# A change to a kernel

A Trainium2 kernel in Tile. Each change is traced through the code before it is run; then its result is given, and at the end why.

## The inputs

From the reference program:

~~~python
D_MODEL = 1024
BATCH = 1
SEQ = 512
DEPTH = 1
GRID_W = 64
CTX_LEN = 256
N_Q_HEADS = 8
N_KV_HEADS = 2
HEAD_DIM = 64
GROUP = N_Q_HEADS // N_KV_HEADS
ATTN_DIM = N_Q_HEADS * HEAD_DIM
KV_DIM = N_KV_HEADS * HEAD_DIM
CONV_DIM = D_MODEL - ATTN_DIM
MIX_DIM = ATTN_DIM + CONV_DIM
CONV_K = 3
OFF_K = ATTN_DIM
OFF_V = OFF_K + KV_DIM
OFF_B = OFF_V + KV_DIM
OFF_C = OFF_B + CONV_DIM
OFF_U = OFF_C + CONV_DIM
MIX_IN_DIM = OFF_U + CONV_DIM
D_FF = 2816
N_MOD = 9
ROPE_THETA = 10000.0
Q_BLOCK = 128
ATTN_SCALE = HEAD_DIM ** -0.5
EPS = 1e-6
CHUNK = 64
N_META = 16
DN_HEADS = 8
DN_DK = 128
DN_DV = 256
DN_CONV = 4
DN_QK = DN_HEADS * DN_DK
DN_V = DN_HEADS * DN_DV
SB_HEADS = 8
SB_DH = 128
SB_W = SB_HEADS * SB_DH
SB_BLOCK = 128
D_FF_2 = -(-8 * D_MODEL // (3 * 256)) * 256
PROJ_WIDTH = 2 * DN_QK + 2 * DN_V + 2 * DN_HEADS + 3 * SB_W + 2 * D_MODEL
RMS_EPS = 1e-6
L2_EPS = 1e-6
_drawn_inputs = setup_inputs
def setup_inputs(seed=0):
    out = dict(first_inputs(seed))
    for name, value in second_inputs(seed + 1).items():
        if name != "x":
            out[name + "_2"] = value
    return out
def setup_inputs(seed=0):
    import zlib
    import numpy as np
    out = dict(_drawn_inputs(seed))
    spreads = {}
    factors = {'norm_ffn1': 5.793,
     'q_norm': 8.0,
     'k_norm': 8.0,
     'attn_out_norm': 4.316,
     'conv_out_norm': 4.358,
     'norm_ffn2': 6.478,
     'norm_mix_gain_2': 4.062,
     'dn_out_norm_gain_2': 8.0,
     'sb_q_norm_gain_2': 27.492,
     'sb_k_norm_gain_2': 26.957,
     'norm_ffn_gain_2': 12.953}
    for name, (base, spread) in spreads.items():
        noise = np.random.default_rng([zlib.crc32(name.encode()), seed]).standard_normal(out[name].shape)
        drawn = base * np.exp(spread * noise) if base else spread * noise
        out[name] = __import__('jax').numpy.asarray(drawn.astype(out[name].dtype))
    for name, factor in factors.items():
        out[name] = (out[name] * factor).astype(out[name].dtype)
    return out
~~~

## The kernel

This version passes the check below. Parts that the changes do not touch are left out, as marked.

~~~python
import heapq
import itertools
from contextlib import ExitStack
import numpy as np
import concourse.bass as bass
import concourse.tile as tile
from concourse import mybir
F32 = mybir.dt.float32
F32R = mybir.dt.float32r
I32 = mybir.dt.int32
AF = mybir.ActivationFunctionType
ALU = mybir.AluOpType
AX = mybir.AxisListType
PSUM = bass.MemoryType.PSUM
P = 128
D = 1024
KD = 8
S = 512
C = 256
NM = 16
T = S + NM
NF = 22
# ... lines 23 to 103 left out
INS = ["xt", "ctxt", "metat", "vec", "cst", "rope", "eye", "wada", "w1i", "w1o", "wmi", "wmo", "w2i", "w2o",
       "win", "wab", "wbd", "wbs", "wo", "w3i", "w3o"]
class K:
# ... lines 107 to 112 left out
        self.V, self.A, self.T = tc.nc.vector, tc.nc.scalar, tc.nc.tensor
# ... lines 114 to 125 left out
    def tt(self, out, a, b, op):
        return self.V.tensor_tensor(out=out, in0=a, in1=b, op=op)
    def stt(self, out, a, s, b, op0, op1):
        return self.V.scalar_tensor_tensor(out=out, in0=a, scalar=s, in1=b, op0=op0, op1=op1)
# ... lines 130 to 133 left out
    def act(self, out, a, func, bias=0.0, scale=1.0, **kw):
        return self.A.activation(out=out, in_=a, func=func, bias=bias, scale=scale, **kw)
    def split(self, h, l, src):
        self.act(h, src, AF.Copy)
        self.tt(l, src, h.bitcast(F32), ALU.subtract)
    def wload(self, ap, n, pre=None):
        raw = self.perm.tile([P, 1024], F32, name="raw", tag="raw", bufs=3)
        if pre is not None:
            pre(raw)
        else:
            dst = raw[:, :n]
            if len(ap.shape) == 3 and ap.shape[1] * ap.shape[2] == n:
                dst = dst.rearrange("p (a b) -> p a b", b=ap.shape[2])
            self.nc.sync.dma_start(dst, ap)
        wh = self.perm.tile([P, 1024], F32R, name="wh", tag="wh", bufs=self.NW)
        wl = self.perm.tile([P, 1024], F32R, name="wl", tag="wl", bufs=self.NW)
        self.split(wh[:, :n], wl[:, :n], raw[:, :n])
        return wh, wl
    def run(self, jobs, bg=None, ahead=1, hold=()):
        loaded = {}
        def load(i):
            if i < len(jobs) and i not in loaded:
                with ExitStack() as es:
                    if i in hold:
                        for ins in self.last_r:
                            es.enter_context(self.tc.issue_after(ins.ins))
                    loaded[i] = [self.wload(*l) for l in jobs[i][0]]
        for i in range(len(jobs)):
            for j in range(i, i + ahead + 1):
                load(j)
            jobs[i][1](loaded.pop(i))
            if bg:
                bg(i)
    def mm3(self, out, w, y, start, stop):
        outs = out if isinstance(out, list) else [out]
        ys = y if isinstance(y, list) else [y]
        for i, (a, b) in enumerate(((0, 0), (0, 1), (1, 0))):
            for o, yy in zip(outs, ys):
                last = self.T.matmul(o, lhsT=w[a], rhs=yy[b], start=start and i == 0, stop=stop and i == 2)
        return last
    def later(self, steps, fn):
        heapq.heappush(self.events, (self.step + steps, next(self.order), fn))
    def tick(self, last):
        with self.tc.issue_after(last.ins):
# ... lines 178 to 182 left out
    def gemm(self, outs, ws, nk, ys, k0=0, start=True, stop=True):
        for k in range(nk):
            wh, wl = ws[k // 8]
            c = (k % 8) * P
            m = self.mm3(outs, (wh[:, c:c + P], wl[:, c:c + P]), ys(k0 + k), start and k == 0, stop and k == nk - 1)
# ... lines 188 to 190 left out
    def open_mm(self, bufs=2):
        self.es_mm.close()
        self.mmb = bufs
        self.pmm = self.es_mm.enter_context(self.tc.tile_pool(name="pmm", bufs=1, space=PSUM))
    def mmtile(self):
        return self.pmm.tile([P, 1024], F32, name="mm", tag="mm", bufs=self.mmb)
    def rsqrt(self, out, v, a):
        self.act(a, v, AF.Ln)
        self.act(out, a, AF.Exp, scale=-0.5)
        square = self.act(a, out, AF.Square)
        self.stt(v, v, -0.5, a, ALU.mult, ALU.mult)
        return square, self.stt(out, v, 1.5, out, ALU.add, ALU.mult)
    def rsqrt_small(self, out, v, a, b):
        self.ts(a.bitcast(I32), v.bitcast(I32), 1, ALU.logical_shift_right)
        self.ts(out.bitcast(I32), a.bitcast(I32), -1.0, ALU.mult, float(0x5F3759DF), ALU.add)
        for _ in range(3):
            self.tt(a, out, out, ALU.mult)
            self.stt(b, v, -0.5, a, ALU.mult, ALU.mult)
            self.stt(out, b, 1.5, out, ALU.add, ALU.mult)
    def pin(self, after):
        with self.tc.issue_after(after.ins):
            return self.A.preload_act_table_set(NEXP)
    def sq_add(self, f, src, lo, hi, pool, scale=1.0):
        if f == 0:
            self.act(self.acc[:, lo:hi], src, AF.Square, scale=scale)
        else:
            q = pool.tile([P, hi - lo], F32, name="sq", tag=f"sq{hi - lo}", bufs=2)
            self.act(q, src, AF.Square, scale=scale)
            self.tt(self.acc[:, lo:hi], self.acc[:, lo:hi], q, ALU.add)
    def r_from_acc(self, r, spans, pool, bank, n=D):
        v = pool.tile([P, 770], F32, name="rv", tag="tg", bufs=1 if pool.name == "m1" else 2)
        a = pool.tile([P, 770], F32, name="ra", tag="tu", bufs=2)
        for i, (ca, cr, k) in enumerate(spans):
            ps = bank()
            self.T.matmul(ps[:, :k], lhsT=self.cs("ones"), rhs=self.acc[:, ca:ca + k], start=True, stop=True)
            self.ts(v[:, cr:cr + k], ps[:, :k], 1.0 / n, ALU.mult, EPS, ALU.add)
            o = slice(cr, cr + k)
            self.last_r = self.rsqrt(r[:, o], v[:, o], a[:, o])
    def make_y(self, k, src, gain, dh, dl):
        self.act(dh, src, AF.Copy, scale=gain)
        self.stt(dl, src, gain, dh.bitcast(F32), ALU.mult, ALU.subtract)
    def ffn(self, kind, w_in, w_out, groups, pool, fin, bg=None, early=None, remade=None):
# ... lines 233 to 237 left out
        def ys(k):
            y, z = self.yh[k], self.yl[k]
            if kind == "A":
                return [(y[:, :512], z[:, :512]), (self.ych[k], self.ycl[k])]
            if kind == "B":
                return [(y[:, :256], z[:, :256]), (y[:, 256:514], z[:, 256:514])]
            return [(y[:, :512], z[:, :512])]
        def outs(ps):
            return {"A": [ps[:, :512], ps[:, 512:770]], "B": [ps[:, :256], ps[:, 512:770]], "C": [ps[:, :512]]}[kind]
        def scaled(ps, nm, more=False):
# ... lines 248 to 264 left out
        def gate2(f):
            def go(ws):
                ps = self.mmtile()
# ... lines 268 to 272 left out
        def up2(f, slot):
            def go(ws):
                ps = self.mmtile()
                self.gemm([ps[:, :512]], ws, KD, remade[1])
                t = pool.tile([P, wide], F32, name="tu", tag="tu", bufs=2)[:, :512]
                hh = pool.tile([P, n], F32R, name="hh", tag=f"hh{slot}")
                hl = pool.tile([P, n], F32R, name="hl", tag=f"hl{slot}")
                self.tt(t, ps[:, :512], gu.pop(f)[:, :512], ALU.mult)
                self.split(hh, hl, t)
                hid[f] = (hh, hl)
            return go
        def gate(f):
            def go(ws, ps=None):
                if ps is None:
                    ps = self.mmtile()
                    self.gemm(outs(ps), ws, KD, ys)
# ... lines 289 to 293 left out
        def up(f, slot):
            def go(ws, ps=None):
                if ps is None:
                    ps = self.mmtile()
                    self.gemm(outs(ps), ws, KD, ys)
                t = scaled(ps, "tu", ws is None)
                g = gu.pop(f)
                hh = pool.tile([P, n], F32R, name="hh", tag=f"hh{slot}")
                hl = pool.tile([P, n], F32R, name="hl", tag=f"hl{slot}")
                for c, o, w, b in parts:
                    if kind == "C":
                        self.tt(t[:, c:c + w], t[:, c:c + w], g[:, c:c + w], ALU.mult)
                    else:
                        self.stt(t[:, c:c + w], t[:, c:c + w], t[:, b:b + 1], g[:, c:c + w], ALU.add, ALU.mult)
                    self.split(hh[:, o:o + w], hl[:, o:o + w], t[:, c:c + w])
                hid[f] = (hh, hl)
            return go
        def out(grp, f, last):
            def go(ws):
                ps = self.mmtile()
                pieces = lambda k: [(hid[grp[k]][0][:, o:o + w], hid[grp[k]][1][:, o:o + w]) for o, _, w in halves]
                self.gemm([ps[:, c:c + w] for _, c, w in halves], ws, len(grp), pieces)
                fin(f, ps, last)
            return go
        jobs = []
        for gi, grp in enumerate(groups):
            for i, f in enumerate(grp):
                new = remade and len(jobs) >= remade[0]
                jobs.append(([(w_in[f], 1024)], (gate2 if new else gate)(f)))
                jobs.append(([(w_in[NF + f], 1024)], (up2 if new else up)(f, i)))
# ... lines 324 to 331 stand in the diff
        lo = [pool.tile([P, S], F32R, name=f"zl{k}", tag=f"zl{k}") for k in range(KD)]
        def one(k):
            t = pool.tile([P, S], F32, name="zt", tag="zt", bufs=2)
            self.tt(t, self.x[k], self.r[:, :S], ALU.mult)
            if shift is None:
                self.make_y(k, t, gain(k), hi[k], lo[k])
            else:
                self.ts(t, t, gain(k), ALU.mult, shift(k), ALU.add)
                self.split(hi[k], lo[k], t)
        def step(i):
            if 0 < i <= KD // 2:
                for k in (2 * i - 2, 2 * i - 1):
                    self.later(4 * (k % 2) + 1, lambda k=k: one(k))
        return step, lambda k: [(hi[k], lo[k])]
    def ada_dma(self, raw, m, k):
        return self.nc.sync.dma_start(raw, self.d["wada"][k * P:(k + 1) * P, m * D:(m + 1) * D])
    def ada_out(self, m, dst, src):
# ... lines 349 to 367 stand in the diff
                self.split(wh, wl, raws[h])
                for i, w in enumerate((wh, wl)):
                    self.T.matmul(ps[h][:4], lhsT=self.csr4[:, k, :], rhs=w, start=k == 0 and i == 0, stop=k == KD - 1 and i == 1)
            yield
# ... lines 372 to 378 stand in the diff
        for i, dst in enumerate((self.mx, self.mc)):
            self.ada_out(m, dst[:, m, :], t[:, :, i])
            self.tt(dst[:, m, :], dst[:, m, :], t[:, :, 2 + i], ALU.add)
    def ada_dve(self, m, pool, psum):
        n = 2 if m < 5 else 1
        acc = [pool.tile([P, 1024], F32, name="aacc", tag=f"aacc{i}", bufs=1) for i in range(n)]
        for k in range(KD):
            raw = pool.tile([P, 1024], F32, name="araw", tag="araw", bufs=2)
            self.ada_dma(raw, m, k)
            for i in range(n):
                c = self.csil[:, k, i:i + 1]
                if k == 0:
                    self.ts(acc[i], raw, c, ALU.mult)
                else:
                    self.stt(acc[i], raw, c, acc[i], ALU.mult, ALU.add)
            yield
        for i in range(n):
            dst = (self.mx, self.mc)[i]
            t = pool.tile([P, 1024], F32, name="atr", tag="araw", bufs=2)
# ... lines 398 to 404 stand in the diff
                self.tt(dst[sl, m, :], ps[sl, :32].rearrange("p (t q) -> p t q", q=4)[:, :, q],
                        self.vec("b_ada", m * 8, 8)[sl], ALU.add)
            yield
    def ffn1(self):
        tc, nc = self.tc, self.nc
        with ExitStack() as es:
            pool = es.enter_context(tc.tile_pool(name="f1", bufs=1, side="left", reuse_waits="tile"))
            psum = es.enter_context(tc.tile_pool(name="pf1", bufs=1, space=PSUM))
            self.ctx = [pool.tile([P, C], F32, name="ctx", tag=f"ctx{k}") for k in range(KD)]
            cs = pool.tile([P, 16], F32, name="cs")
            nc.sync.dma_start(self.vect, self.d["vec"])
            nc.sync.dma_start(self.cst[:, :P], self.d["cst"][:, :P])
            self.csil = pool.tile([P, 8, 2], F32, name="csil")
            cc = self.vec("c", 0, 16)
            self.pin(self.act(cs, cc, AF.Silu))
            self.V.tensor_copy(self.csil, cs.rearrange("p (c k) -> p k c", c=2))
            self.csr4 = pool.tile([P, 8, 4], F32R, name="csr4")
            self.split(self.csr4[:, :, :2], self.csr4[:, :, 2:], self.csil)
            def slots(k):
                wh = self.perm.tile([P, 1024], F32R, name="wh", tag="wh", bufs=self.NW)
                wl = self.perm.tile([P, 1024], F32R, name="wl", tag="wl", bufs=self.NW)
                return [(wh[:, h * 512:(h + 1) * 512], wl[:, h * 512:(h + 1) * 512]) for h in range(2)]
# ... lines 427 to 484 stand in the diff
                        for o, a, b, start, stop in pair if k == 0 else pair[::-1]:
                            self.T.matmul(o, lhsT=a, rhs=b, start=start, stop=stop)
                    post(None, p)
                for k in range(KD):
                    self.act(self.ych[k][:, :2], sh[:, k, 0].bitcast(F32), AF.Copy)
                    self.V.tensor_copy(self.ycl[k][:, :2], sh[:, k, 1].bitcast(F32))
                self.act(self.cstr[:, 0:P], self.cs("sl"), AF.Copy)
                self.act(self.cstr[:, P:2 * P], self.cs("ti"), AF.Copy)
                self.sel = pool.tile([P, P], F32, name="sel")
                nc.sync.dma_start(self.sel, self.d["cst"][:, NPERM + P:])
            g2 = pool.tile([P, 2, 8], F32, name="g2")
            g4 = pool.tile([P, 2, 8], F32, name="g4")
            def rest():
                for m in range(2, 9):
                    yield from self.ada_dve(m, pool, psum)
                    if m == 2:
                        self.ts(g2[:, 0], self.mx[:, 2, :], 0.5, ALU.mult)
                        self.ts(g2[:, 1], self.mc[:, 2, :], 0.5, ALU.mult)
                    if m == 4:
                        for i, mm in enumerate((self.mx, self.mc)):
# ... lines 505 to 511 stand in the diff
                self.stt(self.ctx[f], ps[:, 640:896], g2[:, 1, f:f + 1], self.ctx[f], ALU.mult, ALU.add)
                if last:
                    self.dump("x1", f, self.x[f])
                    self.dump("c1", f, self.ctx[f])
                    self.make_y(f, self.x[f], g4[:, 0, f:f + 1], self.yh[f][:, :512], self.yl[f][:, :512])
                    self.make_y(f, self.ctx[f], g4[:, 1, f:f + 1], self.ych[f][:, 2:], self.ycl[f][:, 2:])
                    for i, m in ((0, self.mx), (1, self.mc)):
                        self.split(self.ych[f][:, i:i + 1], self.ycl[f][:, i:i + 1], m[:, 3, f:f + 1])
                        self.V.tensor_copy(self.yh[f][:, 512:514], self.ych[f][:, 0:2].bitcast(F32))
                        self.V.tensor_copy(self.yl[f][:, 512:514], self.ycl[f][:, 0:2].bitcast(F32))
                    self.sq_add(f, self.x[f], 0, 512, pool)
                    self.sq_add(f, self.ctx[f], 512, 768, pool)
            self.ffn("A", self.d["w1i"], self.d["w1o"], [list(range(0, 8)), list(range(8, 15)), list(range(15, 22))],
# ... lines 525 to 530 stand in the diff
        W = self.d["wmi"]
        with ExitStack() as es:
            pool = es.enter_context(tc.tile_pool(name="m1", bufs=1, side="left", reuse_waits="tile"))
            es_p = es.enter_context(ExitStack())
            psum = es_p.enter_context(tc.tile_pool(name="pm1", bufs=1, space=PSUM))
            tg = "s"
            rope = pool.tile([P, 2 * S], F32, name="rope")
            nc.sync.dma_start(rope, self.d["rope"])
            cos, sin = rope[:, :S], rope[:, S:]
            blk = pool.tile([P, P], F32, name="blk")
            nc.sync.dma_start(blk, self.d["cst"][:, NPERM:NPERM + P])
            bank = lambda: psum.tile([P, 512], F32, name=tg, tag=tg, bufs=2)
            self.r_from_acc(r, [(0, 0, 512), (512, 514, 256)], pool, bank)
# ... lines 544 to 552 left out
            def ysA(k):
                return [(self.yh[k][:, :512], self.yl[k][:, :512]), (self.ych[k], self.ycl[k])]
            def ysB(k):
                y, z = self.yh[k], self.yl[k]
                return [(y[:, :256], z[:, :256]), (y[:, 256:514], z[:, 256:514])]
            def kv_in(ws):
                ps = self.mmtile()
# ... lines 560 to 566 left out
            def x_in(ws, out):
                ps = self.mmtile()
# ... lines 569 to 573 left out
            def head_norm(o, n, gain):
# ... lines 575 to 577 left out
                for c in range(0, n, 512):
                    w = min(512, n - c)
                    ps = bank()
# ... lines 581 to 584 left out
                self.stt(o, o, gain, q[:, :n], ALU.mult, ALU.mult)
# ... lines 586 to 591 left out
            def job_k(ws):
# ... lines 593 to 595 left out
                for g in range(2):
                    a, b = slice(64 * g, 64 * g + 64), slice(64 - 64 * g, 128 - 64 * g)
                    for dst in (a, b):
                        self.act(ksh[g][dst], o[a], AF.Copy)
                    for dst in (a, b):
                        self.tt(ksl[g][dst], o[a], ksh[g][a].bitcast(F32), ALU.subtract)
            def job_v(ws):
                o = kv_in(ws)
                for c0, n in ((0, 4), (4, 2)):
                    ps = psum.tile([P, 512], F32, name="pt", tag="t", bufs=2)
                    for c in range(n):
                        self.T.transpose(ps[:, c * P:(c + 1) * P], o[:, (c0 + c) * P:(c0 + c + 1) * P], self.cs("ident"))
                    src = ps[:, :n * P].rearrange("p (c g d) -> p c g d", c=n, g=2)
                    for g in range(2):
                        self.split(vs[:, c0:c0 + n, g, 0:64], vs[:, c0:c0 + n, g, 64:128], src[:, :, g, :])
            def job_q(j):
                def go(ws):
# ... lines 613 to 616 left out
                    for e in range(2):
                        a, b = slice(64 * e, 64 * e + 64), slice(64 - 64 * e, 128 - 64 * e)
                        t = qs[2 * j + e]
                        self.act(t[a], o[a], AF.Copy)
                        self.tt(t[b], o[a], t[a].bitcast(F32), ALU.subtract)
                return go
            jobs = [([(W[4], 1024)], job_k), ([(W[5], 1024)], job_v)]
            jobs += [([(W[j], 1024)], job_q(j)) for j in range(4)]
            self.run(jobs)
            yc.close()
            es_p.close()
            self.open_mm()
            psum = es_p.enter_context(tc.tile_pool(name="pm2", bufs=1, space=PSUM))
            tg, ns2 = "t", 1
            p2 = es.enter_context(tc.tile_pool(name="m2", bufs=1, side="right", reuse_waits="tile"))
            def unit(h, half):
                g, e, j = h // 4, h % 2, h // 2
                pr = []
                for qt in range(2):
                    q0 = (half * 2 + qt) * P
                    lq = qs[h][:, q0:q0 + P]
                    sx = psum.tile([P, 1024], F32, name="sx", tag="s2", bufs=ns2)
                    for i, kk in enumerate((ksh[g], ksl[g])):
# ... lines 640 to 645 left out
                    self.act(pt, sx[:, :768], AF.Exp, bias=st[:, 2:3], scale=0.125, accum_out=st[:, 3:4])
                    self.V.reciprocal(st[:, 6:7], st[:, 3:4])
                    self.act(pt, pt, AF.Copy, scale=st[:, 6:7])
                    pr.append(pt)
                    yield
                pp = []
                for c in range(3):
                    ps = psum.tile([P, 512], F32, name="pt", tag="t", bufs=2)
# ... lines 654 to 660 left out
                    pp.append((h_, l_))
                yield
                ps = psum.tile([P, 512], F32, name="pt", tag="t", bufs=2)
# ... lines 664 to 668 left out
                self.act(tmp[:64], ps[64:, :256], AF.Copy)
                self.tt(at[j][64 * e:64 * e + 64, half * 256:half * 256 + 256], ps[:64, :256], tmp[:64], ALU.add)
                if e == 1 and half == 1:
                    self.dump("a", j, at[j])
                    self.make_y(j, at[j], self.vec("attn_out_norm", j), qs[2 * j], qs[2 * j + 1])
                    self.sq_add(j, at[j], 512, 1024, p2)
                yield
            def attention():
                act = []
                todo = [(h, half) for h in range(8) for half in range(2)]
                while todo or act:
                    if todo and len(act) < 3:
                        act.append(unit(*todo.pop(0)))
                    for u in list(act):
                        if next(u, "end") == "end":
                            act.remove(u)
                        yield
            gen = attention()
            def bg(i):
                for _ in range(5):
                    next(gen, None)
            hold = {}
            def job_in(nm, j):
                def go(ws):
                    t = p2.tile([P, 514], F32, name=nm, tag=nm, bufs=1) if nm != "cc" else pool.tile([P, 768], F32, name=nm, tag="to", bufs=2)
                    if nm == "cu":
# ... lines 695 to 702 left out
                        self.stt(sct[j], t[:, 1:513], w(1), sct[j], ALU.mult, ALU.add)
                        self.stt(sct[j], t[:, 2:514], w(2), sct[j], ALU.mult, ALU.add)
# ... lines 705 to 713 left out
            jobs = []
            for j in range(4):
                jobs += [([(W[10 + j], 1024)], job_in("cc", j)), ([(W[14 + j], 1024)], job_in("cu", j)),
                         ([(W[6 + j], 1024)], job_in("cb", j))]
            self.run(jobs, bg)
            g7 = pool.tile([P, 8], F32, name="g7")
            self.stt(g7, self.mx[:, 7, :], 1.0, self.vec("norm_ffn2", 0, 8), ALU.add, ALU.mult)
            def job_out(ops, f, last):
                def go(ws):
                    ps = self.mmtile()
                    self.gemm([ps[:, :512]], ws, 4, lambda k: [ops[k]])
                    t = pool.tile([P, 770], F32, name="tu", tag="tu", bufs=2)[:, :512]
                    self.tt(t, ps[:, :512], (ra if last else rc)[:, :512], ALU.mult)
                    self.stt(self.x[f], t, self.mx[:, 5, f:f + 1], self.x[f], ALU.mult, ALU.add)
                    if last:
                        self.dump("x2", f, self.x[f])
                        self.make_y(f, self.x[f], g7[:, f:f + 1], self.yh[f][:, :512], self.yl[f][:, :512])
                        for i in range(2):
                            self.split(self.yh[f][:, 512 + i:513 + i], self.yl[f][:, 512 + i:513 + i], self.mx[:, 6, f:f + 1])
# ... lines 733 to 735 left out
            co = [(self.yh[j][:, :512], self.yl[j][:, :512]) for j in range(4)]
            for j in range(4):
                self.make_y(j, sct[j], self.vec("conv_out_norm", j), *co[j])
            rc = pool.tile([P, 770], F32, name="to", tag="to", bufs=2)
            self.r_from_acc(rc, [(0, 0, 256), (256, 256, 256)], pool, bank, n=512)
            ao = [(qs[2 * j], qs[2 * j + 1]) for j in range(4)]
            ra = pool.tile([P, 770], F32, name="to", tag="to", bufs=2)
            def finish(ws):
                for _ in gen:
                    pass
                self.r_from_acc(ra, [(512, 0, 512)], pool, bank, n=512)
            jobs = [([(wo[f, :, 4:8, :], 512)], job_out(co, f, False)) for f in range(KD)]
            jobs.insert(7, ([], finish))
            jobs += [([(wo[f, :, 0:4, :], 512)], job_out(ao, f, True)) for f in range(KD)]
            self.run(jobs, bg)
            self.r_from_acc(self.r, [(0, 0, 256), (256, 256, 256)], pool, bank)
    def ffn2(self):
        tc, nc = self.tc, self.nc
        with ExitStack() as es:
            pool = es.enter_context(tc.tile_pool(name="f2", bufs=1, side="left", reuse_waits="tile"))
# ... lines 756 to 780 left out
    def mixer2(self, upto):
        tc, nc, d = self.tc, self.nc, self.d
        es = ExitStack()
        with es:
            b2 = es.enter_context(tc.tile_pool(name="b2", bufs=1, side="left", reuse_waits="tile"))
# ... lines 786 to 793 left out
            po = es_o.enter_context(tc.tile_pool(name="osb", bufs=1, side="left", reuse_waits="tile"))
            osb = [(po.tile([P, S], F32R, name="oh", tag=f"oh{h}"), po.tile([P, S], F32R, name="ol", tag=f"ol{h}")) for h in range(8)]
            es_1 = es.enter_context(ExitStack())
            p1 = es_1.enter_context(tc.tile_pool(name="p1", bufs=1, side="right", reuse_waits="tile"))
            self.es_mm.close()
            q1 = es_1.enter_context(tc.tile_pool(name="q1", bufs=1, space=PSUM))
# ... lines 800 to 916 left out
            def job_k(h):
                def go(ws):
                    ps = mT()
                    self.gemm([ps[:, :264], ps[:, 512:776]], ws, KD, ysT)
                    src = v2(ps)[:, :, :264]
                    hh = p1.tile([P, T], F32R, name="kh", tag="kh", bufs=2)
                    hl = p1.tile([P, T], F32R, name="kl", tag="kl", bufs=2)
# ... lines 924 to 940 left out
            def job_q(h):
                def go(ws):
# ... lines 943 to 947 left out
                    def norm():
# ... lines 949 to 954 left out
                        hh = p1.tile([P, S], F32R, name="qh", tag="qh", bufs=2)
                        hl = p1.tile([P, S], F32R, name="ql", tag="ql", bufs=2)
# ... lines 957 to 983 left out
            def sb_head(h):
                hd = heads.pop(h)
                (qh, ql), (kh, kl), rk = hd["q"], hd["k"], hd["rk"]
                acc = {}
# ... lines 988 to 1006 left out
                def second(j, m, c0, ls, lkh, lkl):
                    if j == 4:
                        acc["suf"] = q1.tile([P, 512], F32, name="suf", tag="suf")
# ... lines 1010 to 1013 left out
                def third(j, m, c0, ls, lkh, lkl):
# ... lines 1015 to 1020 left out
                    wh = p1.tile([P, 512], F32R, name="wh", tag="wh", bufs=2)[:m, c0:]
                    wl = p1.tile([P, 512], F32R, name="wl", tag="wl", bufs=2)[:m, c0:]
# ... lines 1023 to 1026 left out
                def fourth(j, m, c0, *_):
                    if j == 4:
                        acc["pv"] = q1.tile([P, 512], F32, name="pv", tag="pv")
# ... lines 1030 to 1054 left out
            jobs = []
# ... lines 1056 to 1084 left out
            def free_osb():
                es_o.close()
                pb.append(es.enter_context(tc.tile_pool(name="bd", bufs=1, side="left", reuse_waits="tile")))
# ... lines 1088 to 1098 left out
            def last(f, ps):
# ... lines 1100 to 1103 left out
                mgh.append(pb[0].tile([P, S], F32R, name="mgh", tag=f"bd{f}"))
                mgl.append(b2.tile([P, S], F32R, name="mgl", tag=f"ms{f}"))
# ... lines 1106 to 1109 left out
            pg = es.enter_context(tc.tile_pool(name="mg", bufs=1, side="left", reuse_waits="tile"))
# ... lines 1111 to 1122 left out
    def delta(self, es, eg, gl, kdl, beta, g5, bd, first, free, tail, last):
        tc, nc, d = self.tc, self.nc, self.d
        dl = es.enter_context(tc.tile_pool(name="dl", bufs=1, side="right", reuse_waits="tile"))
# ... lines 1126 to 1130 left out
        def bank(tag="d"):
            return qd.tile([P, 512], F32, name=tag, tag=tag, bufs=2)
        def tile_(tag, n, bufs=1, dt=F32):
            pool = self.dl2 if tag[:2] in ("og", "sz") else dl
            return pool.tile([P, n], dt, name=tag, tag=tag, bufs=bufs)
        def free_osb(ws):
            free()
            self.dl2 = es.enter_context(tc.tile_pool(name="dl2", bufs=1, side="left", reuse_waits="tile"))
# ... lines 1139 to 1177 left out
        def prep(h):
# ... lines 1179 to 1245 left out
            ps = bank()
            for c in range(4):
                self.T.matmul(ps[:, c * P:(c + 1) * P], lhsT=ch(kt, c), rhs=ch(qt, c, 0), start=True, stop=True)
            ps2 = bank()
# ... lines 1250 to 1259 left out
            for j in range(31):
                w, n = min(j + 1, 8), 31 - j
                self.tt(t3[:, :n, :w], l3[:, j + 1:, j:j + 1].to_broadcast([68, n, w]), x3[:, j:j + 1, :w].to_broadcast([68, n, w]), ALU.mult)
                self.tt(x3[:, j + 1:, :w], x3[:, j + 1:, :w], t3[:, :n, :w], ALU.subtract)
                if j % 8 == 7:
                    yield
            XQ = tile_("xt", 256)
# ... lines 1267 to 1279 left out
        def inverse(h):
# ... lines 1281 to 1286 left out
            ps = bank()
            for c in range(4):
                self.T.transpose(c_(ps, c), c_(XT, c), idn)
            self.act(X, ps, AF.Copy)
            self.tt(m3(M), m3(L), bc(cs("m5")), ALU.mult)
            ps = bank()
            for c in range(4):
                self.T.matmul(c_(ps, c), lhsT=c_(M, c), rhs=c_(XT, c), start=True, stop=True)
            self.act(t1, ps, AF.Copy)
            yield
            ps = bank()
# ... lines 1298 to 1300 left out
            self.tt(XT, XT, ps, ALU.subtract)
            yield
            ps, ps2 = bank(), bank()
            for c in range(4):
                self.T.matmul(c_(ps, c), lhsT=c_(M, c), rhs=c_(XT, c), start=True, stop=True)
            self.act(t1, ps, AF.Copy)
            for c in range(4):
                self.T.transpose(c_(ps2, c), c_(XT, c), idn)
            self.act(X, ps2, AF.Copy)
            ps = bank()
            for c in range(4):
                self.T.matmul(c_(ps, c), lhsT=c_(X, c), rhs=c_(t1, c), start=True, stop=True)
            self.tt(XT, XT, ps, ALU.subtract)
            yield
        def values(h, half):
            s = st[h]
            co, vt = s["co"], s[f"v{half}"]
            if half == 0:
                s.update(vb=tile_("vb", 1024), vbm=tile_("vbm", 256))
            vb, vbm = s["vb"], s["vbm"]
            ps, psm = bank("e"), bank("e")
# ... lines 1322 to 1324 left out
            for c in range(4):
                self.act(vb[:, c * 256 + half * P:c * 256 + (half + 1) * P], ps[:, c * P:(c + 1) * P], AF.Copy, scale=co[:, c:c + 1])
            self.act(vbm[:16, half * P:(half + 1) * P], psm[:16, :P], AF.Copy, scale=co[:16, 4:5])
        def scan(h):
# ... lines 1329 to 1331 left out
            ps = bank("e")
            self.T.matmul(ps[:16, :256], lhsT=s["XTm"][:16, :16], rhs=s["vbm"][:16], start=True, stop=True)
            vn = tile_("vn", 256, 2)
            self.act(vn[:16], ps[:16, :256], AF.Copy)
            ps = bank("e")
            self.T.matmul(ps[:, :256], lhsT=s["kdm"][:16], rhs=vn[:16], start=True, stop=True)
            S0 = tile_("S", 256, 2)
            self.act(S0, ps[:, :256], AF.Copy)
# ... lines 1340 to 1342 left out
            for c in range(4):
                ps = bank("e")
# ... lines 1345 to 1347 left out
                self.stt(vi, ps[:, :256], co[:, 10 + c:11 + c], vb[:, c * 256:(c + 1) * 256], ALU.mult, ALU.add)
                oq = tile_("oq", 256, 2)
                self.act(oq, ps[:, 256:], AF.Copy, scale=co[:, 18 + c:19 + c])
                yield
                ps = bank("e")
                self.T.matmul(ps[:, :256], lhsT=ch(XT, c, 0), rhs=vi, start=True, stop=True)
                vn = tile_("vn", 256, 2)
                self.act(vn, ps[:, :256], AF.Copy)
                yield
                ps = bank("e")
                if c < 3:
                    self.T.matmul(ps[:, 256:], lhsT=ch(kd, c, 0), rhs=vn, start=True, stop=True)
                    S1 = tile_("S", 256, 2)
                    self.stt(S1, S0, gl[:, c, h:h + 1], ps[:, 256:], ALU.mult, ALU.add)
# ... lines 1362 to 1364 left out
                self.stt(oc, ps[:, :256], co[:, 14 + c:15 + c], oq, ALU.mult, ALU.add)
# ... lines 1366 to 1376 left out
        def gated(h):
            s = st[h]
            og = []
            for half in range(2):
                ps = bank("e")
                for c in range(4):
                    self.T.transpose(ps[:, c * P:(c + 1) * P], s["o"][:, c * 256 + half * P:c * 256 + (half + 1) * P], idn)
                z = s[f"z{half}"]
                self.stt(z, ps, self.vec("dn_out_norm_gain_2", half), z, ALU.mult, ALU.mult)
                self.dump("og", 2 * h + half, z)
                gh, gl_ = tile_(f"ogh{half}", S, 1, F32R), tile_(f"ogl{half}", S, 1, F32R)
                self.split(gh, gl_, z)
                og.append((gh, gl_))
            s["og"] = og
        def job_b(h, part):
            def go(ws):
                (wh, wl), og = ws[0], st[h]["og"]
                for j in range(4):
                    f = 4 * part + j
                    if j % 2 == 0:
                        pair = self.mmtile()
                    ps = pair[:, j % 2 * 512:j % 2 * 512 + 512]
                    for i in range(2):
                        c = i * 512 + j * P
                        self.mm3([ps], (wh[:, c:c + P], wl[:, c:c + P]), [og[i]], i == 0, i == 1)
                    if h == 0:
                        self.act(bd[f], ps, AF.Copy)
                    elif h < 7:
                        self.tt(bd[f], bd[f], ps, ALU.add)
                    else:
                        last(f, ps)
            return go
        def step(gen):
            return ([], lambda ws: [None for _ in gen()])
        def w_b(h, part):
            return d["wbd"][2 * h:2 * h + 2, :, part * 512:(part + 1) * 512].rearrange("i p c -> p i c")
# ... lines 1413 to 1419 left out
        jobs = kq(0) + [step(lambda: prep(0))] + vv(0) + first[:4] + [step(lambda: inverse(0)), step(lambda: scan(0))]
        jobs += first[4:] + [([], free_osb)]
        for h in range(1, 10):
            g, b = h - 1, h - 2
            bj = [([(w_b(b, i), 1024)], job_b(b, i)) for i in range(2)] if 0 <= b else []
            if h == 9:
                jobs += bj
                continue
            if h < 8:
                jobs += kq(h) + [step(lambda h=h: prep(h))]
            zj = [([(Wn[32 + 2 * g + i], 1024)], job_z(g, i)) for i in range(2)]
            if g > 0:
                jobs += [step(lambda g=g: inverse(g))] + vv(g) + zj[:1] + [step(lambda g=g: scan(g))]
            else:
                jobs += zj[:1]
            jobs += bj[:1] + zj[1:] + bj[1:]
            jobs += [([], lambda ws, g=g: gated(g))]
            if h == 8:
                jobs += tail
        self.run(jobs, ahead=2)
    def ffn3(self):
        tc, nc = self.tc, self.nc
        with ExitStack() as es:
            pool = es.enter_context(tc.tile_pool(name="f3", bufs=1, side="left", reuse_waits="tile"))
# ... lines 1444 to 1446 left out
            pad = pool.tile([P, 32], F32, name="pad2")
            nc.vector.memset(pad[:, :1], 0.0)
            psum = es.enter_context(tc.tile_pool(name="pf3", bufs=1, space=PSUM))
            self.r_from_acc(self.r, [(0, 0, 512)], pool, lambda: psum.tile([P, 512], F32, name="sb"))
            def fin(f, ps, last):
                self.tt(self.x[f], self.x[f], ps[:, :512], ALU.add)
                if last:
                    nc.sync.dma_start(self.d["out"][f], self.x[f])
            self.ffn("C", self.d["w3i"], self.d["w3o"], [list(range(0, 8)), list(range(8, 15)), list(range(15, 22))], pool, fin,
                     bg=step, remade=(7, y))
    def body(self, upto=9):
        tc, nc = self.tc, self.nc
# ... lines 1459 to 1465 stand in the diff
            self.cstr = perm.tile([P, 2 * P], F32R, name="cstr")
            self.x = [perm.tile([P, S], F32, name=f"x{k}", tag=f"x{k}") for k in range(KD)]
            self.mx = perm.tile([P, 9, 8], F32, name="mx")
            self.yh = [perm.tile([P, T], F32R, name=f"yh{k}", tag=f"yh{k}") for k in range(KD)]
            self.yl = [perm.tile([P, T], F32R, name=f"yl{k}", tag=f"yl{k}") for k in range(KD)]
            self.mc = perm.tile([P, 5, 8], F32, name="mc")
            self.acc = perm.tile([P, 2 * S], F32, name="acc")
            self.r = perm.tile([P, 2 + S + C], F32, name="r")
            self.last_silu = None
            yc = es.enter_context(ExitStack())
            pyc = yc.enter_context(tc.tile_pool(name="yc", bufs=1, side="right", reuse_waits="tile"))
            self.ych = [pyc.tile([P, 2 + C], F32R, name=f"ych{k}", tag=f"ych{k}") for k in range(KD)]
            self.ycl = [pyc.tile([P, 2 + C], F32R, name=f"ycl{k}", tag=f"ycl{k}") for k in range(KD)]
# ... lines 1479 to 1482 left out
            with tc.issue_after(pre.ins):
# ... lines 1484 to 1490 left out
            with tc.issue_after(pre.ins):
# ... lines 1492 to 1507 left out
~~~

## The check

Each version is built for the chip and then run in the instruction-level simulator with its race detector on. The run must end, and the outputs must be finite and agree with the reference within bounds. A version can fail by a data race, a semaphore race, a deadlock, NaN or inf, wrong values, a read of memory that it has not written, or a refusal by the build. The simulator fills memory that was never written with NaN and refuses most reads of bytes that still belong to an earlier tile. Tile gives a tile its slot at its first write; tiles of one tag take their slots in the order in which the code first writes them, while other ready work may be reordered; a deadlock over slots is found when the kernel is built.

## Change 1, to the kernel above

~~~diff
--- before.py
+++ after.py
@@ -324,8 +324,8 @@
             for f in range(KD):
                 jobs.append(([(w_out[f, :, grp[0]:grp[-1] + 1, :], len(grp) * P)], out(grp, f, gi == len(groups) - 1)))
         if early:
-            early(jobs[0][1], jobs[1][1])
-            jobs = jobs[2:]
+            early([j[1] for j in jobs[:3]])
+            jobs = jobs[3:]
         self.run(jobs, bg, hold=() if early else (3,))
     def remake(self, pool, gain, shift):
         hi = [pool.tile([P, S], F32R, name=f"zh{k}", tag=f"zh{k}") for k in range(KD)]
@@ -349,19 +349,20 @@
         self.tt(dst, src, self.vec("b_ada", m * 8, 8), ALU.add)
     def ada_raw(self, m, k, pool):
         src = self.d["wada"][k * P:(k + 1) * P, m * D:(m + 1) * D]
-        if m == 0 and k < 4:
-            raw = [pool.tile([P, 768], F32, name="hr", tag=f"{q}{k}")[:, :512] for q in ("hh", "hl")]
+        if k < 4 if m == 0 else k > 4:
+            i = k if m == 0 else k - 1
+            raw = [pool.tile([P, 768], F32, name="hr", tag=f"{q}{i}")[:, :512] for q in ("hh", "hl")]
             for h in range(2):
-                self.nc.sync.dma_start(raw[h], src[:, h * 512:(h + 1) * 512])
+                self.last_load = self.nc.sync.dma_start(raw[h], src[:, h * 512:(h + 1) * 512])
             return raw
-        if k < 6 if m == 0 else k % 5 < 3:
+        if k < 6 if m == 0 else k < 3:
             raw = self.perm.tile([P, 1024], F32, name="raw", tag="raw", bufs=3)
         else:
             raw = pool.tile([P, 1024], F32, name="araw", tag="araw", bufs=2)
         self.last_load = self.nc.sync.dma_start(raw, src)
         return [raw[:, :512], raw[:, 512:]]
     def ada_pe(self, m, pool, psum, halves):
-        ps = [psum.tile([P, 512], F32, name="ap", tag="b0", bufs=2) for _ in range(2)]
+        ps = [psum.tile([P, 512], F32, name="ap", tag="b", bufs=2) for _ in range(2)]
         for k in range(KD):
             raws = self.ada_raw(m, k, pool)
             for h, (wh, wl) in enumerate(halves(k)):
@@ -372,7 +373,7 @@
         row = pool.tile([P, 1024], F32, name="row", tag="araw", bufs=2)
         self.act(row[:4, :512], ps[0][:4], AF.Copy)
         self.V.tensor_copy(row[:4, 512:], ps[1][:4])
-        tp = psum.tile([P, 512], F32, name="sb", tag="b1", bufs=2)
+        tp = psum.tile([P, 512], F32, name="sb", tag="b", bufs=2)
         t = tp[:, :32].rearrange("p (f c) -> p f c", c=4)
         for f in range(KD):
             self.T.transpose(t[:, f, :], row[:4, f * P:(f + 1) * P], self.cs("ident")[:4, :4])
@@ -398,7 +399,7 @@
             self.V.transpose(t, acc[i])
             rd = pool.tile([P, 32], F32, name="ard", tag="ard", bufs=2)
             self.V.tensor_reduce(out=rd, in_=t.rearrange("p (b j) -> p b j", j=32), axis=AX.X, op=ALU.add)
-            ps = psum.tile([P, 512], F32, name="aps", tag="b0", bufs=2)
+            ps = psum.tile([P, 512], F32, name="aps", tag="b", bufs=2)
             self.T.matmul(ps[:, :32], lhsT=self.sel, rhs=rd, start=True, stop=True)
             for q in range(4):
                 sl = slice(32 * q, 32 * q + 32)
@@ -427,58 +428,100 @@
             def spare(k):
                 i = 4 + 2 * (k % 2)
                 return [tuple(pool.tile([P, 768], F32R, name=q, tag=f"{q}{i + h}")[:, :512] for q in ("hh", "hl")) for h in range(2)]
-            def after_last(ap):
-                last = self.last_load
-                def dma(raw):
-                    with tc.issue_after(last.ins):
-                        nc.sync.dma_start(raw, ap)
-                return dma
+            def in_order(dst, ap):
+                with tc.issue_after(self.last_load.ins):
+                    self.last_load = nc.sync.dma_start(dst, ap)
             nc.vector.memset(self.r[:, 512:514], 1.0)
             for _ in self.ada_pe(1, pool, psum, slots):
                 pass
-            w = [None, None]
-            w[0] = self.wload(None, 1024, after_last(self.d["w1i"][0]))
-            with tc.issue_after(self.last_load.ins):
-                for k in range(KD):
-                    nc.sync.dma_start(self.x[k], self.d["xt"][k])
-                    nc.sync.dma_start(self.ctx[k], self.d["ctxt"][k])
-            w[1] = self.wload(None, 1024, after_last(self.d["w1i"][NF]))
+            raws = []
+            def load_w(f):
+                raws.append(self.perm.tile([P, 1024], F32, name="raw", tag="raw", bufs=3))
+                in_order(raws[-1], self.d["w1i"][f])
+            for k in range(KD):
+                in_order(self.x[k], self.d["xt"][k])
+                in_order(self.ctx[k], self.d["ctxt"][k])
+                if k in (0, 3):
+                    load_w((0, NF)[k // 3])
             ga = pool.tile([P, 2, 8], F32, name="ga")
             self.stt(ga[:, 0], self.mx[:, 1, :], 1.0, self.vec("norm_ffn1", 0, 8), ALU.add, ALU.mult)
             self.stt(ga[:, 1], self.mc[:, 1, :], 1.0, self.vec("norm_ffn1", 0, 8), ALU.add, ALU.mult)
+            def part(k, src, i, dh, dl):
+                self.act(dh, src, AF.Copy, scale=ga[:, i, k:k + 1])
+                return self.stt(dl, src, ga[:, i, k:k + 1], dh.bitcast(F32), ALU.mult, ALU.subtract)
+            ylo = []
             for k in range(KD):
-                self.make_y(k, self.x[k], ga[:, 0, k:k + 1], self.yh[k][:, :512], self.yl[k][:, :512])
-                self.make_y(k, self.ctx[k], ga[:, 1, k:k + 1], self.ych[k][:, 2:], self.ycl[k][:, 2:])
+                part(k, self.x[k], 0, self.yh[k][:, :512], self.yl[k][:, :512])
+                ylo.append(part(k, self.ctx[k], 1, self.ych[k][:, 2:], self.ycl[k][:, 2:]))
+            w = []
+            def split_w(lo_after):
+                raw = raws[len(w)]
+                wh = self.perm.tile([P, 1024], F32R, name="wh", tag="wh", bufs=self.NW)
+                wl = self.perm.tile([P, 1024], F32R, name="wl", tag="wl", bufs=self.NW)
+                self.act(wh, raw, AF.Copy)
+                with tc.issue_after(lo_after.ins):
+                    self.tt(wl, raw, wh.bitcast(F32), ALU.subtract)
+                w.append((wh, wl))
+            split_w(ylo[3])
             nc.sync.dma_start(self.cst[:, P:], self.d["cst"][:, P:NPERM])
-            def early(gate, up):
+            def early(posts):
                 ys = lambda k: [(self.yh[k][:, :512], self.yl[k][:, :512]), (self.ych[k][:, 2:], self.ycl[k][:, 2:])]
                 ps = [self.mmtile(), self.mmtile()]
-                outs = [[p[:, :512], p[:, 514:770]] for p in ps]
                 two = lambda p: p[:, 508:1024].rearrange("p (a b) -> p a b", b=258)[:, :, 4:6]
                 gen = self.ada_pe(0, pool, psum, spare)
+                def passes(i, k, which, start=False, stop=False):
+                    for q, (a, b) in enumerate(which):
+                        for c, y in zip((slice(0, 512), slice(514, 770)), ys(k)):
+                            last = self.T.matmul(ps[i][:, c], lhsT=w[i][a][:, k * P:(k + 1) * P], rhs=y[b], start=start and q == 0, stop=stop and q == len(which) - 1)
+                    return last
                 for k in range(KD):
-                    self.mm3(outs[0], (w[0][0][:, k * P:(k + 1) * P], w[0][1][:, k * P:(k + 1) * P]), ys(k), k == 0, k == KD - 1)
+                    passes(0, k, ((0, 0), (0, 1)), start=k == 0)
                 for k in range(KD):
-                    if k < 5:
-                        self.mm3(outs[1], (w[1][0][:, k * P:(k + 1) * P], w[1][1][:, k * P:(k + 1) * P]), ys(k), k == 0, False)
-                    next(gen)
-                    for j in range(2 * k, min(2 * k + 2, KD)):
+                    passes(0, k, ((1, 0),), stop=k == KD - 1)
+                split_w(ylo[7])
+                squares = []
+                def square(j):
+                    with ExitStack() as es:
+                        es.enter_context(tc.issue_after(ylo[-1].ins))
                         q = self.acc if j == 0 else pool.tile([P, 770], F32, name="sq", tag="tg" if j % 2 else "tu", bufs=2)
                         self.act(q[:, :512], self.x[j], AF.Square)
                         self.act(q[:, 512:768], self.ctx[j], AF.Square)
                         if j:
-                            nc.gpsimd.tensor_tensor(out=self.acc[:, :768], in0=self.acc[:, :768], in1=q[:, :768], op=ALU.add)
-                    if k == KD - 2:
-                        bank = lambda: psum.tile([P, 512], F32, name="sb", tag="b1", bufs=2)
-                        self.r_from_acc(self.r, [(0, 0, 512), (512, 514, 256)], pool, bank)
-                for k in range(5, KD):
-                    self.mm3(outs[1], (w[1][0][:, k * P:(k + 1) * P], w[1][1][:, k * P:(k + 1) * P]), ys(k), False, k == KD - 1)
+                            self.tt(self.acc[:, :768], self.acc[:, :768], q[:, :768], ALU.add)
+                def mod(k):
+                    next(gen)
+                    square(k)
+                three = ((0, 0), (0, 1), (1, 0))
+                passes(1, 0, three, start=True)
+                for k in range(KD):
+                    if k:
+                        passes(1, k, three, stop=k == KD - 1)
+                    if k % 2 or k == 6:
+                        mod(len(squares))
+                        squares.append(k)
+                    if k == 4:
+                        load_w(1)
+                        split_w(ylo[-1])
+                ps.append(self.mmtile())
+                def half(c, y, k, mods=()):
+                    for q, (a, b) in enumerate(three):
+                        self.T.matmul(ps[2][:, c], lhsT=w[2][a][:, k * P:(k + 1) * P], rhs=y[b], start=k == 0 and q == 0, stop=k == KD - 1 and q == 2)
+                for k in range(KD):
+                    half(slice(0, 512), ys(k)[0], k)
+                    if k in (1, 4, 6):
+                        mod(len(squares))
+                        squares.append(k)
+                bank = lambda: ps[2][:, 512:]
+                self.r_from_acc(self.r, [(0, 0, 512)], pool, bank)
                 for _ in gen:
                     pass
+                self.r_from_acc(self.r, [(512, 514, 256)], pool, bank)
+                for k in range(KD):
+                    half(slice(514, 770), ys(k)[1], k)
                 sh = pool.tile([P, 8, 2, 2], F32R, name="sh")
                 for i, m in ((0, self.mx), (1, self.mc)):
                     self.split(sh[:, :, 0, i], sh[:, :, 1, i], m[:, 0, :])
-                for p, (wh, wl), post in zip(ps, w, (gate, up)):
+                for p, (wh, wl), post in zip(ps, w, posts):
                     for k in range(KD):
                         c = slice(k * P, (k + 1) * P)
                         pair = [(two(p), wh[:, c], sh[:, k], k == 0, k == KD - 1), (p[:, 512:514], wl[:, c], sh[:, k, 0], False, False)]
@@ -505,7 +548,7 @@
                             self.stt(g4[:, i], mm[:, 4, :], 1.0, self.vec("norm_mix", 0, 8), ALU.add, ALU.mult)
             gen = rest()
             def bg(i):
-                if i > 2:
+                if i > 0:
                     next(gen, None)
             def fin(f, ps, last):
                 self.stt(self.x[f], ps[:, 128:640], g2[:, 0, f:f + 1], self.x[f], ALU.mult, ALU.add)
@@ -525,6 +568,7 @@
                      pool, fin, bg, early)
             for _ in gen:
                 pass
+        self.open_mm()
     def mixer1(self, yc):
         tc, nc = self.tc, self.nc
         r = self.r
@@ -1459,7 +1503,7 @@
         with ExitStack() as es:
             perm = self.perm = es.enter_context(tc.tile_pool(name="perm", bufs=1, side="left", reuse_waits="tile"))
             self.es_mm = es.enter_context(ExitStack())
-            self.open_mm()
+            self.open_mm(3)
             self.NW = 3
             self.vect = perm.tile([P, NV], F32, name="vec")
             self.cst = perm.tile([P, NPERM], F32, name="cst")
~~~

### Trace

1. Hunks in order.
   - `ffn`: hands three posts to `early` and drops three jobs.
   - `ada_raw`: new homes for raws (tags `hh/hl{i}`, `raw`, `araw`), with `last_load` set in the split branch too.
   - `ada_pe` and `ada_dve`: PSUM tags `b0`/`b1` merge into `b`, bufs 2.
   - `ffn1` body: `in_order`, `load_w`, `part` and `split_w` replace `after_last` and `wload`.
   - `early`: a third product `ps[2]`, accumulator adds moved from gpsimd to Vector, and `r` sums through `ps[2][:, 512:]`.
   - `bg`: `i > 0`. End of `ffn1`: `self.open_mm()`. `body`: `open_mm(3)`.

2. Do the PSUM banks fit? `mm` is [P,1024] F32 = 4096 bytes, 2 banks, times 3 = 6. Tag `b` has 2 banks. The total is 8 of 8. No printed line of ffn1 keeps a `b0` or `b1`. `mixer1` opens tags `s` and `t` with two each = 4 banks; the new `self.open_mm()` first closes the three-slot pool and opens two slots = 4, total 8. It stands after the `with` of ffn1, so `pf1` is already closed.

3. Can the merged tag `b` deadlock? `ada_pe` takes both slots. `self.act(row[:4, :512], ps[0][:4], AF.Copy)` and the `tensor_copy` of `ps[1]` are their last reads, and both precede the first transpose into `tp`. So `tp` takes a slot that one of those reads has freed. `ada_pe(0)` starts after `ada_pe(1)` ended in code. During it nothing else takes `b`, since `bank` now returns part of `ps[2]`. `ada_dve` uses one `aps` at a time and starts later. No circle appears.

4. Raw homes, m=1: k=0..2 use `raw`, k=3,4 use `araw`, k=5,6,7 give i=4,5,6, tags hh4..hh6 and hl4..hl6. m=0: k=0..3 use hh0..hh3, k=4,5 `raw`, k=6,7 `araw`. `spare` uses hh4..hh7 and hl4..hl7 for m=0, so its first write to hh4 needs the m=1 k=5 raw to be free. That raw's last reader is `self.split(wh, wl, raws[h])` in the finished generator. Each half is 512 of 768 columns, fully written by the DMA. The spares do not meet m=0's raws: indices 4..7 against 0..3.

5. Tag `raw`, bufs 3, in first-write order: m1 k0, k1, k2, w1i[0], w1i[NF], w1i[1], m0 k4, m0 k5. When is w1i[1] asked for? In the `passes(1, ...)` loop the mods fall at k=1,3, then `load_w(1)` at k=4; two generator steps have run, both on hh/hl tags. So it takes slot 2, freed by m1 k2. m0 k4 takes slot 0, freed by `split_w(ylo[3])`; m0 k5 takes slot 1, freed by `split_w(ylo[7])`. Both splits stand earlier in the code.

6. Could the added issue edges close a cycle? `in_order` chains each DMA behind the previous `last_load`, always an earlier instruction on the same queue: x0, ctx0, w0, x1 .. ctx3, wNF, x4 .. ctx7, and in `early` w1i[1] behind the load of m0 k1. The subtract for w[0] follows `ylo[3]`, a Vector op needing ctx[3], `ych[3]` and `ga`; none needs w[0]. m0 k4 may wait on that subtract, but x3 and ctx3 do not wait on m0 k4. `square` orders Vector adds behind `ylo[7]`, traced before. All edges point backward. They order issue only; data waits come from the tile accesses.

7. Which weight goes with which post? `raws[len(w)]` gives raws[0], raws[1], raws[2], loaded with w1i[0], w1i[NF], w1i[1]. The jobs list begins gate(0), up(0), gate(1), and w_in[1] is gate 1's weight. `wh`/`wl` have NW=3 slots, so all three stay live to the correction loop. The next `wload` in `run` comes after the posts in code. The remaining first job is `up(1, 1)`, which pops the gu of gate 1. The inner lines of `gate` and `scaled` are left out.

8. Accumulation for ps[0]: first sweep start at k=0 on (0,0), one start in each bank (0:512 and 514:770). The second sweep adds (1,0), stop at k=7. The three products hi·hi, hi·lo, lo·hi are all there. ps[1]: k=0 by the separate call with start, k=1..7 in the loop under `if k`, stop at 7; each k once. Widths are 512 and 256 against slices 512 and 256.

9. ps[2]: does the `r` matmul spoil the group? `half(slice(0, 512), ...)` lives in the first bank only. `bank` gives the second. The ones matmul with `start=True` clears bits for that bank alone. The Trainium skill's PSUM page puts the zero region at the 2 KiB bank by quadrant, so the first-bank sum is safe. Then `self.ts` reads 512 columns, the second ones matmul overwrites 256, `ts` reads again, and only then does `half(slice(514, 770), ...)` start with its own clear. These are accesses to one tile, so the Vector reads are ordered against the later PE writes.

10. Corrections: `two(p)` covers 512:514 and 770:772 (508+258+4). With start at k=0 it clears the second bank's bits after 514:770 is complete, for all three p; data stays. At k=0 the start runs first; for later k the reversed pair keeps the stop last. Every ps[2] column read with that layout is written, as for ps[0].

11. Generator count: mods at k=1,3,5,6,7 are five (squares 0..4), then k=1,4,6 three more (5..7). `ada_pe` yields eight times, and `for _ in gen` runs its tail. All eight squares precede the first `r_from_acc`. j=0 writes acc 0:512 and 512:768 directly; later adds read 768 fully written columns of q. The add is now a Vector `tensor_tensor`, SBUF with SBUF, legal, all starting at partition 0. The `rv`/`ra` tiles use tags tg/tu after the squares; the second call writes and reads 514:770 of new tiles. r is covered by 0:512, the memset at 512:514, and 514:770.

12. Is `g2` written before `fin` reads it? After the cut, group 0 leaves 16−3 = 13 jobs, indices 0..12. `bg` advances at 1..12, twelve times. `ada_dve(2)` yields 8+2 = 10, so the eleventh `next` writes g2, before job 13. One to spare. With `i > 2` only ten would have come. `g4` needs 31; before the last group's outputs there are 12+8+22+14 = 56. Met. `self.sel` is loaded in `early`, before any of these.

13. Remaining names: `after_last` and `outs` in `early` have no remaining printed reader. `cs("ones")` comes from `self.cst[:, P:]`, whose load still precedes `early`. `last_load` is set by m=1 k=7 in the hh branch, so the first `in_order` has a predecessor. `mods=()` is unused. The local `es` in `square` shadows nothing it needs. `ps[2][:, 512:]` sliced again by `[:, :k]` is an ordinary view of a view.

14. Weighing: no fault was found. The riskiest new access is the `r` matmul in the second bank of ps[2], closed by `half(slice(514, 770), ys(k)[1], k)` coming after both reads and starting afresh. What remains is scheduling of slots under the issue edges, and the unseen `scaled` lines. The forecast is a pass.

Verdict before the run: it passes the check (chance of passing: 88 in 100).

### Result

The version passed the check.

## Why change 1 passed

A near version read memory that it had not written, or went out of bounds:

~~~text
RuntimeError: Attempt to read data for sbuf tensor g2_316 (id: 97) accessed memory that's uninitialized
~~~

From that version to this one:

~~~diff
--- before.py
+++ after.py
@@ -549,5 +549,5 @@
             gen = rest()
             def bg(i):
-                if i > 2:
+                if i > 0:
                     next(gen, None)
             def fin(f, ps, last):
~~~

The change could most easily have broken at the first write of `g2`, which is tied to how many background steps run before `fin`. `g2` is written in `rest()` only after `ada_dve(2)` has finished. That generator yields 8 times in its k loop and 2 times in its second loop, so the write comes with the eleventh `next(gen, None)`.

`jobs = jobs[3:]` leaves 16 − 3 = 13 jobs of group 0, numbered 0 to 12. Job 13 is the first output job, and its `fin` reads `g2[:, 0, f:f + 1]` before `bg(13)` runs.

- With `if i > 0:`, `bg` advances at 1 to 12, twelve times. The write comes at `bg(11)`, with one advance to spare.
- With `if i > 2:`, it advances at 3 to 12, ten times. The first `fin` is then traced before the write. That is the near version's message: `g2_316` read uninitialized.

Before the change, `jobs[2:]` left 14 jobs, and advances at 3 to 13 made exactly eleven. There was no margin, so removing one job left the count one short. The deciding rule comes from the code: a read written ahead of its producer has nothing to wait for. The message confirms it.

On a chip. No chip run of this version is shown, and a pass in the simulator leaves that open.

The trace in hindsight. The forecast was right. Step 12 decided it: 13 jobs, twelve advances, the eleventh writes `g2`, and "With `i > 2` only ten would have come", which is the near version's fault. Its `g4` count also holds on recount: 31 needed, 56 available. Step 14 named the `ps[2]` bank as the riskiest access rather than this margin of one. Step 7 left the inner lines of `gate` and `scaled` open. The pass settles, for the simulator, that doubt and the slot scheduling under the issue edges that step 14 kept open.

To carry over. When a change removes jobs from a loop whose callback drives a generator, recount the advances before the first reader of each tile the generator writes, and compare with its yields plus one.
